# A change to a kernel

A Trainium2 kernel in raw Bass. Each change is traced through the code before it is run; then its result is given, and at the end why.

## The inputs

From the reference program:

~~~python
D_MODEL = 1024
BATCH = 1
SEQ = 256
DEPTH = 2
HEAD_DIM = 64
HEADS_PER_GROUP = 8
DILATION_GROUPS = ((128, 1), (512, 4), (2048, 16))
N_GROUPS = len(DILATION_GROUPS)
N_ATTN_HEADS = N_GROUPS * HEADS_PER_GROUP
QKV_WIDTH = N_ATTN_HEADS * HEAD_DIM
ATTN_OUT = HEADS_PER_GROUP * HEAD_DIM
CONV_WIDTH = D_MODEL
CONV_K = 3
D_FF = ((8 * D_MODEL // 3) + 127) // 128 * 128
IN_WIDTH = 3 * QKV_WIDTH + 3 * CONV_WIDTH + 2 * D_MODEL
NUM_BUCKETS = 32
MAX_DISTANCE = 2048
BLOCK = 128
N_SUB = 3
EPS = 1e-6
NEG_INF = -1e30
DEPTH_2 = 1
CHUNK = 64
N_HEADS = 16
N_KV_HEADS = 4
WINDOW = 128
WINDOW_CHUNKS = WINDOW // CHUNK
N_BUCKETS = 32
MAX_DISTANCE_2 = 128
LRU_WIDTH = D_MODEL
LRU_BLOCKS = 16
LRU_BLOCK = LRU_WIDTH // LRU_BLOCKS
CONV_WIDTH_2 = 4
LRU_C = 8.0
D_FF_2 = 2816
RMS_EPS = 1e-6
Q_W = N_HEADS * HEAD_DIM
KV_W = N_KV_HEADS * HEAD_DIM
IN_W = Q_W + 2 * KV_W + 2 * LRU_WIDTH
N_BRANCHES = 2
NEG_INF_2 = -1e30
_drawn_inputs = setup_inputs
def setup_inputs(seed=0):
    out = dict(first_inputs(seed))
    for name, value in second_inputs(seed + 1).items():
        if name != "x":
            out[name + "_2"] = value
    return out
def setup_inputs(seed=0):
    import zlib
    import numpy as np
    out = dict(_drawn_inputs(seed))
    spreads = {}
    factors = {'rg_a_b_2': 4.374, 'attn_sinks_2': 8.0, 'ffn2_post_g_2': 3.552}
    for name, (base, spread) in spreads.items():
        noise = np.random.default_rng([zlib.crc32(name.encode()), seed]).standard_normal(out[name].shape)
        drawn = base * np.exp(spread * noise) if base else spread * noise
        out[name] = __import__('jax').numpy.asarray(drawn.astype(out[name].dtype))
    for name, factor in factors.items():
        out[name] = (out[name] * factor).astype(out[name].dtype)
    return out
~~~

## The kernel

This version passes the check below. Parts that the changes do not touch are left out, as marked.

~~~python
import itertools
import math
from contextlib import ExitStack
import concourse.bass as bass
from concourse import mybir
F32 = mybir.dt.float32
F32R = mybir.dt.float32r
ALU = mybir.AluOpType
ACT = mybir.ActivationFunctionType
AX = mybir.AxisListType.X
P = 128
T = 256
D = 1024
KC = D // P
FF = 2816
UC = 256
# ... lines 17 to 19 left out
QKV = 1536
# ... lines 21 to 25 left out
BASE = [sum(UNITS[k] for k in STAGES[:s]) for s in range(len(STAGES))]
# ... lines 27 to 34 left out
TAIL_AT1, TAIL_AT2 = 30, 14
# ... lines 36 to 64 left out
    for s, kind in enumerate(STAGES):
# ... lines 66 to 86 left out
def ffn_ada(s):
# ... lines 88 to 91 left out
    units = [(p0, u) for u in range(u0, 12 if p1 > p0 else u1)] + [(p1, u) for u in range(u1 if p1 > p0 else 0)]
    units = iter(units)
# ... lines 94 to 102 left out
TAIL_ADA = (0, 1, 3, 5, 7, 9, 11)
# ... lines 104 to 137 left out
def build(nc, a, out):
    ctx = ExitStack()
    with ctx:
        def sb(name, shape, dt=F32, where=None):
            return (where or ctx).enter_context(nc.sbuf_tensor(name, shape, dt))
        def sem(name):
            return ctx.enter_context(nc.semaphore(name))
# ... lines 145 to 155 left out
        nl, nh = nn[:, 0, :, :], nn[:, 1, :, :]
        acc = sb("acc", [P, 3 * D])
        cH = sb("cH", [P, KC, T], F32R)
        cL = sb("cL", [P, KC, T], F32R)
        gate_b = sb("gate_b", [P, D])
        f1 = sb("f1", [P, 512])
        f2 = sb("f2", [P, 512])
        f3 = sb("f3", [P, 512])
        oH1 = sb("oH1", [P, 4, T], F32R)
        oL1 = sb("oL1", [P, 4, T], F32R)
        ident = sb("ident", [P, P])
        small = sb("small", [P, 8])
        ones, spare, eps, rinv, halves2 = small[:, 0:1], small[:, 1:2], small[:, 2:4], small[:, 4:6], small[:, 6:8]
# ... lines 169 to 183 left out
            S = sb("S", [P, 2, 768], F32, r)
# ... lines 185 to 203 left out
        with ExitStack() as r:
            q1 = sb("q1", [P, 12, T], F32, r)
            k1 = sb("k1", [P, 12, T], F32, r)
            v1 = sb("v1", [P, 2, QKV], F32, r)
        with ExitStack() as r:
# ... lines 209 to 215 stand in the diff
            with ExitStack() as rr:
                q2 = sb("q2", [P, KC, T], F32, rr)
                k2 = sb("k2", [P, 2, T], F32, rr)
                k2s = sb("k2s", [P, 2, T], F32, rr)
                v2 = sb("v2", [P, 2, T], F32, rr)
            with ExitStack() as rr:
                mH2 = sb("mH2", [P, KC, T], F32R, rr)
                mL2 = sb("mL2", [P, KC, T], F32R, rr)
                ya2 = sb("ya2", [P, 512], F32, rr)
                m322 = sb("m322", [P, 512], F32, rr)
# ... lines 226 to 237 left out
        def gate_home2(kind, j):
# ... lines 239 to 261 left out
        PA = ctx.enter_context(nc.psum_tensor("PA", [P, 1024], F32))
        PB = ctx.enter_context(nc.psum_tensor("PB", [P, 1024], F32))
        PC = ctx.enter_context(nc.psum_tensor("PC", [P, 2048], F32))
        prod = [PA[:, 0:512], PA[:, 512:1024], PC[:, 1536:2048]]
        both = [PA[:, :], PC[:, 0:1024], PC[:, 1024:2048]]
# ... lines 267 to 296 left out
        hi_done, lo_done, unit_done = sem("hi_done"), sem("lo_done"), sem("unit_done")
# ... lines 298 to 312 left out
        sc_done, sc_free = sem("sc_done"), sem("sc_free")
        lg_done, ex_done, t_done = sem("lg_done"), sem("ex_done"), sem("t_done")
        nm_done, pt_done, av_done = sem("nm_done"), sem("pt_done"), sem("av_done")
# ... lines 316 to 321 stand in the diff
        const_done, rowsT, vec_done, cs_done = sem("const_done"), sem("rowsT"), sem("vec_done"), sem("cs_done")
        lines_mm, lines_sb, lines_out = sem("lines_mm"), sem("lines_sb"), sem("lines_out")
# ... lines 324 to 335 left out
        win_v = a["w_in"].rearrange("l (k p) f -> l p k f", p=P)
        wco_v = a["w_conv_out"].rearrange("l (k p) f -> l p k f", p=P)
        wao_v = a["w_attn_out"].rearrange("l (k p) f -> l p k f", p=P)
        wo_v = a["w_o"].rearrange("l (k p) f -> l p k f", p=P)
# ... lines 340 to 343 left out
        win2_v = a["w_in_2"].rearrange("l (k p) f -> l p k f", p=P)
        wgate2_v = a["w_gate_2"].rearrange("l (k p) f -> l p k f", p=P)
# ... lines 346 to 365 stand in the diff
            return [(q2, hp, e * HD, k2 if kv % 2 == e else k2s, kv // 2, kv * HD)
                    for e in range(2)]
# ... lines 368 to 373 left out
        def d_ready(eng, s, t, h):
            if (t, h) == (1, 1):
                eng.wait_ge(unit_done, BASE[s] + UNITS[STAGES[s]])
# ... lines 377 to 380 left out
        def _(sp):
            def load(n, *srcs):
                if n >= 3:
                    sp.wait_ge(lo_done, n - 2)
                else:
                    sp.wait_ge(ada_p, n + 1)
                dst = raw[:, n % 3, :].rearrange("p (k f) -> p k f", k=srcs[0].shape[1])
                w = srcs[0].shape[2]
                if n < 2:
                    for g, src in enumerate(srcs):
                        sp.dma_start(dst[:, 0:2, g * w:(g + 1) * w], src[:, 0:2, :]).then_inc(raw_half[n], 16)
                    for g, src in enumerate(srcs):
                        sp.dma_start(dst[:, 2:4, g * w:(g + 1) * w], src[:, 2:4, :]).then_inc(raw_full[n], 16)
                    return
                for g, src in enumerate(srcs):
                    sp.dma_start(dst[:, :, g * w:(g + 1) * w], src).then_inc(raw_full[n % 3], 16)
# ... lines 397 to 400 left out
            def load_ada(unit):
                if unit is None:
                    return
                p, u = unit
                n = ada_no(p, u)
                src = ada_v[p // 3][:, :, (p % 3) * 3 * D + u * UC:(p % 3) * 3 * D + (u + 1) * UC]
                if n in TWICE:
                    if n == TWICE[0]:
                        sp.wait_ge(lines_out, LINES_OUT)
                    else:
                        sp.wait_ge(ada_used, TWICE[TWICE.index(n) - 1] + 1)
                    sp.dma_start(ada_b, src).then_inc(ada_full2, 16)
                    return
                if n == 0:
                    sp.wait_ge(ada_p, 4)
                else:
                    sp.wait_ge(ada_used, n - 1 if n - 1 in TWICE else n)
                sp.dma_start(raw[:, 3, :].rearrange("p (k f) -> p k f", k=KC), src).then_inc(raw_full[3], 16)
            def ffn(s, g_v, u_v, d_v):
# ... lines 420 to 432 left out
                load(b + down_unit(0), d_v[0])
                for i in range(NG - 2):
                    up(i + 2, 0)
                    if i:
                        load_ada(mid[i + 1])
                    up(i + 2, 1)
                    load_ada(end[i + 2])
# ... lines 440 to 451 stand in the diff
                b = BASE[s]
                for n in range(6):
                    e = n % 2
                    load(b + n, win_v[l][:, 4 * e:4 * e + 4, 2 * QKV + n // 2 * 512:2 * QKV + (n // 2 + 1) * 512])
                    if n == 3:
                        load_ada(mix_ada(s)[0])
                for n in range(12):
                    c = n % 2 * QKV + n // 2 * UC
                    load(b + 6 + n, win_v[l][:, :, c:c + UC])
                    if n in MIX_ADA:
                        load_ada(mix_ada(s)[MIX_ADA.index(n) + 1])
                for n in range(12):
                    c = 3 * QKV + n % 3 * D + n // 3 * UC
# ... lines 465 to 473 stand in the diff
                ffn(3 * l, wg_v[2 * l], wu_v[2 * l], wd_v[2 * l])
                mixer(3 * l + 1, l)
                ffn(3 * l + 2, wg_v[2 * l + 1], wu_v[2 * l + 1], wd_v[2 * l + 1])
            ffn(6, *[v[0] for v in ffn2_v[0]])
            for n, c in enumerate([5, 4, 0, 6, 1, 10, 7, 2, 11, 8, 3, 12, 9]):
                load(BASE[7] + n, win2_v[0][:, :, c * UC:(c + 1) * UC])
            load(BASE[7] + 13, wgate2_v[0][:, :, D:D + UC])
# ... lines 481 to 487 stand in the diff
                    sp.wait_ge(x_done, x_ready(8, t, h))
                    sp.dma_start(out[t * P:(t + 1) * P, h * 512:(h + 1) * 512], x[:, t, h * 512:(h + 1) * 512])\
# ... lines 490 to 492 left out
        def _(gp):
            gp.memset(ident[:, :], 0.0).then_inc(const_done, 1)
            gp.memset(ones[:, :], 1.0).then_inc(const_done, 1)
            gp.memset(eps[:, 0:1], EPS).then_inc(const_done, 1)
            gp.memset(eps[:, 1:2], 4 * EPS).then_inc(const_done, 1)
# ... lines 498 to 504 left out
            def load_gate(s):
# ... lines 506 to 512 left out
                gp.dma_start(gate_b[:, :], src.to_broadcast([P, D])).then_inc(gb_full, 16)
            gp.wait_ge(unit_done, 4)
            load_gate(0)
            gp.wait_ge(lines_sb, 1)
            for copy in range(COPIES):
                gp.wait_ge(unit_done, 4 + copy // 3)
# ... lines 519 to 544 left out
            for l in range(DEPTH):
                load_gate(3 * l + 1)
                gp.wait_ge(unit_done, BASE[3 * l + 1] + 10)
# ... lines 548 to 578 left out
        def _(act):
            A = nc.scalar.activation
            def split(n):
                act.wait_ge(raw_full[n % 3], RAW_FULL[n])
                if PREV[n] >= 0:
                    act.wait_ge(unit_done, finished(PREV[n]))
                A(parts_of(n)[0], raw_of(n), ACT.Copy).then_inc(hi_done, 1)
            def after(n):
                act.wait_ge(unit_done, finished(n))
            def ones_wide():
                A(ones_w[:, :], ident[:, :], ACT.Identity, scale=0.0, bias=1.0).then_inc(ones_rdy, 1)
            def gate_high(p):
                act.wait_ge(ada_used, ada_no(p, 11) + 1)
                A(gate_hi, acc[:, 2 * D:3 * D], ACT.Copy).then_inc(gate_h, 1)
            sums = itertools.count(1)
            def row_first(e, source, ready, k):
                E = STAT[e]
                ready(0)
                A(f2[:, :], source(0), ACT.Square, accum_out=rowsq[:, E, 0:1]).then_inc(sq_done, 1)
                act.wait_ge(sq_done, next(sums))
                A(rowsq[:, E, 2:3], rowsq[:, E, 0:1], ACT.Identity, scale=k / D,
                  bias=eps[:, (0 if k == 1.0 else 1):(1 if k == 1.0 else 2)]).then_inc(sq_done, 1)
                next(sums)
            def row_second(e, source, ready, k):
                E = STAT[e]
                ready(1)
                A(f2[:, :], source(1), ACT.Square, accum_out=rowsq[:, E, 1:2]).then_inc(sq_done, 1)
# ... lines 606 to 622 left out
            def apply(Aq, t, between=None):
# ... lines 624 to 630 left out
                def evict(c):
                    return A(ub[:, c, :], PC[:, t * D + c * P:t * D + (c + 1) * P], ACT.Identity,
                             scale=gain[:, c:c + 1], bias=(z8 if shift is None else shift)[:, c:c + 1])
# ... lines 634 to 791 left out
            def tail(s, at, units, banks, to_gate, gbias, mH, m32, n0, *per_chunk):
                b = BASE[s] + at
                for n, (kind, j) in enumerate(units):
                    last = n == len(units) - 1
                    if n < len(per_chunk):
                        per_chunk[n]()
                    if last:
                        split(b + n + 3)
                    after(b + n)
                    if kind == "yc" and not last:
                        split(b + n + 3)
                    if kind in ("ga", "gc"):
                        dst = to_gate(kind, j)
                        if gbias is None:
                            A(dst[:, :], banks[n], ACT.Tanh, scale=0.5).then_inc(sg_done, 1)
                        else:
                            for m in range(2):
                                c = gbias + (KC if kind == "ga" else 0) + 2 * j + m
                                i = A(dst[:, m * T:(m + 1) * T], banks[n][:, m * T:(m + 1) * T],
                                      ACT.Tanh, scale=0.5, bias=vec[:, c:c + 1])
                            i.then_inc(sg_done, 1)
                    elif kind == "yc":
                        act.wait_ge(m32_done, n0 + j + 1)
                        A(mH[:, 2 * j:2 * j + 2, :].rearrange("p c t -> p (c t)"), m32[:, :], ACT.Copy,
                          scale=0.5).then_inc(mH_done, 1)
                    if last:
                        split(b + n + 4)
                    elif kind != "yc":
                        split(b + n + 3)
                A(spare[:, :], eps[:, 0:1], ACT.Sqrt)
# ... lines 822 to 831 left out
            A(cs[:, :], PA[:, 512:512 + KC], ACT.Silu).then_inc(cs_done, 1)
# ... lines 833 to 869 left out
            A(lamk[:, 1, :], lamk[:, 0, :], ACT.Exp, scale=-1.0).then_inc(lam_a, 1)
            act.wait_ge(lam_a, 2)
            A(lamk[:, 2, :], lamk[:, 1, :], ACT.Ln, bias=1.0).then_inc(lam_a, 1)
            A(lamk[:, 3, :], vec[:, V_LAM:V_LAM + KC], ACT.Relu, scale=-1.0).then_inc(lam_a, 1)
# ... lines 874 to 887 left out
            def mixer(s, l):
# ... lines 889 to 897 left out
                for n in range(12):
                    after(b + 6 + n)
                    A((k1 if n % 2 else q1)[:, n // 2 * 2:n // 2 * 2 + 2, :],
                      both[n % 3].rearrange("p (c e t) -> p c e t", c=2, e=2)[:, :, 1, :], ACT.Copy).then_inc(qa_done, 1)
# ... lines 902 to 908 left out
                for j in range(4):
# ... lines 910 to 916 left out
                    A(f1[:, :], prod[0], ACT.Copy).then_inc(cv_act, 1)
                    split(c + 3)
                    after(c + 1)
                    A(f2[:, :], prod[1], ACT.Copy).then_inc(cv_act, 1)
# ... lines 921 to 923 left out
                    if j:
                        chunk_high(l * 4 + j - 1, j - 1, oH1)
                    after(c + 2)
                    split(c + 5)
                def last_weights():
                    pair_weights_out(l, 7)
# ... lines 930 to 938 stand in the diff
                def between():
                    split(BASE[s + 1] + 1)
# ... lines 941 to 961 left out
            A(k2[:, :, :].rearrange("p c t -> p (c t)"), prod[1], ACT.Copy).then_inc(kq_done, 1)
# ... lines 963 to 969 left out
            def gate2(dst, kind, j, o):
# ... lines 971 to 973 left out
                i.then_inc(sg_done, 1)
# ... lines 975 to 985 left out
            def lru(j, stage):
# ... lines 987 to 990 left out
                elif stage == 1:
                    act.wait_ge(lru_v, 6 * j + 3)
                    A(lt, lw, ACT.Sqrt).then_inc(lru_a, 1)
                else:
                    act.wait_ge(lru_v, 6 * j + 5)
                    A(cH[:, 2 * j:2 * j + 2, :].rearrange("p c t -> p (c t)"), lw, ACT.Copy).then_inc(cH_done, 1)
# ... lines 997 to 999 left out
            for hu in range(2 * len(SPREAD)):
                c, u = chunk_of(hu), hu // 2 - 1
                j, i = divmod(hu - 2, 6)
                if i == 4 and 0 <= j < 4:
# ... lines 1004 to 1006 left out
                    A(gl, prod[(1, 0, 1, 0)[j]], ACT.Copy).then_inc(gc_done, 1)
# ... lines 1008 to 1035 left out
            def last_chunks():
# ... lines 1037 to 1044 left out
        def _(dve):
            V = nc.vector
            def split(n):
                dve.wait_ge(hi_done, n + 1)
                h, l = parts_of(n)
                V.tensor_tensor(l, raw_of(n), h.bitcast(F32), ALU.subtract).then_inc(lo_done, 1)
# ... lines 1051 to 1062 left out
            def after(n):
                dve.wait_ge(unit_done, finished(n))
# ... lines 1065 to 1074 left out
            def ada(unit):
                if unit is None:
                    return
                n = ada_no(*unit)
                if n in TWICE:
                    dve.wait_ge(ada_full2, (TWICE.index(n) + 1) * 16)
                    ada_unit(unit[1] * UC, ada_b, ada_used)
                else:
                    dve.wait_ge(raw_full[3], ada_full(n) * 16)
                    ada_unit(unit[1] * UC, raw[:, 3, :].rearrange("p (k f) -> p k f", k=KC), ada_used)
# ... lines 1085 to 1164 left out
            def add_gated(s, t, halves=(0, 1)):
                for h in halves:
                    xh = x[:, t, h * 512:(h + 1) * 512]
# ... lines 1168 to 1174 left out
            def final_norm(t):
# ... lines 1176 to 1178 left out
                for h in range(2):
                    xh = x[:, t, h * 512:(h + 1) * 512]
# ... lines 1181 to 1189 left out
            def post_added(s, t, between=None):
# ... lines 1191 to 1193 left out
                for h, f in enumerate((f1, f3)):
                    xh = x[:, t, h * 512:(h + 1) * 512]
# ... lines 1196 to 1202 left out
            def change(s, early, midway, behind):
# ... lines 1204 to 1237 left out
                elif s == 6:
# ... lines 1239 to 1241 left out
                    dve.drain()
# ... lines 1243 to 1264 left out
            def ffn(s, fo, first=None):
# ... lines 1266 to 1280 left out
                def low_tile(i, t):
                    dve.wait_ge(hH_done, (fo * NG + i) * 2 + t + 1)
                    V.tensor_tensor(by_tile(hid(cL, i))[:, t], turned(i)[:, t], by_tile(hid(cH, i))[:, t].bitcast(F32),
                                    ALU.subtract).then_inc(hL_done, 1)
# ... lines 1285 to 1321 left out
            def logits(s):
# ... lines 1323 to 1330 left out
                V.tensor_tensor(logits2(s), SC.rearrange("p (g n) -> p g n", g=2)[:, :, 256 - w:257],
                                b[:, :, ::-1] if w == 256 else b[:, :, w::-1], ALU.add).then_inc(sc_free, 1)
                dve.drain()
                V.reduce_max(negm[:, s % 4, :], logits2(s), AX, negate=True).then_inc(lg_done, 1)
            def normalise(s):
# ... lines 1336 to 1338 left out
                dve.drain()
# ... lines 1340 to 1343 left out
            def pair_logits(l, n):
# ... lines 1345 to 1356 left out
                dve.drain()
                V.reduce_max(negm[:, n % 4, :], S1[:, :].rearrange("p (i k) -> p i k", i=2), AX, negate=True)\
                    .then_inc(lg_done, 1)
            def pair_normalise(l, n):
                dve.wait_ge(ex_done, l * PAIRS + n + 1)
                V.reciprocal(rinv[:, :], ssum[:, n % 4, :])
                dve.drain()
# ... lines 1364 to 1366 left out
                v_.then_inc(nm_done, 1)
            def chunk_low(n, c, oH, oL):
# ... lines 1369 to 1399 stand in the diff
                        V.scalar_tensor_tensor(mL[:, 2 * j:2 * j + 2, :].rearrange("p c t -> p (c t)"), m32[:, :], 0.5,
                                               mH[:, 2 * j:2 * j + 2, :].rearrange("p c t -> p (c t)").bitcast(F32),
                                               ALU.mult, ALU.subtract).then_inc(mL_done, 1)
                        dve.wait_ge(mL_done, n0 + j + 1)
                    if kind != "yc":
                        split(b + n + 3)
                split(b + len(units) + 3)
            dve.wait_ge(const_done, 8)
            V.tensor_tensor(halves2, ident[:, 0:33:32], ident[:, 64:97:32], ALU.add)
# ... lines 1409 to 1416 left out
            V.tensor_copy(vec[:, :], PA[:, 0:384]).then_inc(vec_done, 1)
# ... lines 1418 to 1426 left out
            dve.drain()
# ... lines 1428 to 1441 left out
            dve.drain()
# ... lines 1443 to 1445 left out
            def small_terms():
# ... lines 1447 to 1454 left out
                dve.drain().then_inc(lines_sb, 1)
                dve.wait_ge(lam_a, 4)
                V.tensor_scalar(lamk[:, 4, :], lamk[:, 1, :], 1.0, None, ALU.add)
                dve.drain()
                V.tensor_scalar(lamk[:, 5, :], lamk[:, 4, :], -1.0, None, ALU.add)
                dve.drain()
                V.tensor_tensor(lamk[:, 5, :], lamk[:, 1, :], lamk[:, 5, :], ALU.subtract)
                V.reciprocal(lamk[:, 0, :], lamk[:, 4, :])
                dve.drain()
                V.tensor_tensor(lamk[:, 5, :], lamk[:, 5, :], lamk[:, 0, :], ALU.mult)
                V.tensor_tensor(lamk[:, 2, :], lamk[:, 2, :], lamk[:, 3, :], ALU.add)
                dve.drain()
                V.tensor_tensor(lamk[:, 2, :], lamk[:, 2, :], lamk[:, 5, :], ALU.add)
                dve.drain()
# ... lines 1469 to 1471 left out
                dve.drain()
            def mixer(s, l):
                b = BASE[s]
                V.tensor_copy(cwl[:, :], vec[:, l * 24 + V_CONV:l * 24 + V_CONV + 24])
                for n in range(18):
                    if n == 12:
                        gates_in(s)
                    if n >= 6:
                        dve.wait_ge(qa_done, l * 12 + n - 5)
                        o = (k1 if n % 2 else q1)[:, (n - 6) // 2 * 2:(n - 6) // 2 * 2 + 2, :]
                        V.tensor_tensor(o, both[n % 3].rearrange("p (c e t) -> p c e t", c=2, e=2)[:, :, 0, :], o,
                                        ALU.add).then_inc(qk_done, 1)
# ... lines 1484 to 1490 left out
                def conv(j, taps):
                    for tap in taps:
                        if tap:
                            dve.drain()
# ... lines 1495 to 1504 left out
                    if taps[-1] == 2:
                        dve.drain()
                        V.tensor_tensor(f3[:, :], f3[:, :], f1[:, :], ALU.mult).then_inc(c32_done, 1)
# ... lines 1508 to 1512 left out
                def last_conv():
                    conv(3, (2,))
                    conv_low(3)
                def last_chunk():
                    chunk_low(l * 4 + 3, 3, oH1, oL1)
                for j in range(4):
# ... lines 1519 to 1529 left out
                    if j:
                        chunk_low(l * 4 + j - 1, j - 1, oH1, oL1)
                    after(c + 2)
                    dve.wait_ge(cv_act, (l * 4 + j + 1) * 2)
                    for m in range(2):
                        V.tensor_tensor(by_parity(m, 4), prod[2][:, m * T:(m + 1) * T].rearrange("p (e n) -> p e n", e=2),
                                        f2[:, m * T:(m + 1) * T].rearrange("p (e n) -> p e n", e=2), ALU.mult)
# ... lines 1537 to 1545 stand in the diff
                def early():
                    split(BASE[s + 1] + 1)
                    late()
                if s < 6:
                    change(s, nothing, late, behind)
                elif s == 6:
# ... lines 1552 to 1565 left out
            V.tensor_copy(m322[:, :], prod[0]).then_inc(v2_done, 1)
# ... lines 1567 to 1573 left out
            def lru(j, stage):
                if stage == 0:
# ... lines 1576 to 1580 left out
                    V.scalar_tensor_tensor(ig, ig, 1.0, xc, ALU.add, ALU.mult).then_inc(lru_v, 1)
                elif stage == 1:
                    dve.wait_ge(lru_a, 3 * j + 2)
                    V.tensor_tensor(lw, ra, ra, ALU.mult)
                    dve.drain()
                    V.scalar_tensor_tensor(lw, lw, 1.0, lt, ALU.add, ALU.mult).then_inc(lru_v, 1)
                elif stage == 2:
                    dve.wait_ge(lru_a, 3 * j + 3)
                    V.scalar_tensor_tensor(lt, lt, 0.5, ig, ALU.mult, ALU.mult).then_inc(lru_v, 1)
                    dve.drain()
# ... lines 1591 to 1593 left out
                    dve.drain()
                    dve.wait_ge(gl_done, j + 1)
                    V.tensor_tensor(lw, lw, gl, ALU.mult).then_inc(lru_v, 1)
                else:
                    dve.wait_ge(cH_done, 8 + j + 1)
                    V.tensor_tensor(cL[:, 2 * j:2 * j + 2, :].rearrange("p c t -> p (c t)"), lw,
                                    cH[:, 2 * j:2 * j + 2, :].rearrange("p c t -> p (c t)").bitcast(F32),
                                    ALU.subtract).then_inc(lru_v, 1)
            def conv2(j):
                after(b + 3 + 3 * j)
                V.tensor_copy(cpad[:, :, 4:4 + T], prod[1 - j % 2].rearrange("p (c t) -> p c t", c=2)).then_inc(cp_done, 1)
                dve.drain()
# ... lines 1606 to 1611 left out
            def taps2(j, taps):
                for tap in taps:
                    dve.drain()
# ... lines 1615 to 1620 left out
            for hu in range(2 * len(SPREAD)):
# ... lines 1622 to 1634 left out
                if i == 4 and 1 <= j < 4:
                    lru(j - 1, 3)
                    dve.drain()
# ... lines 1638 to 1642 left out
                    lru(j - 1, 2)
                if hu % 2 == 1 and u >= 0:
                    split(b + 6 + u)
# ... lines 1646 to 1653 stand in the diff
        def _(pe):
            MM = nc.tensor.matmul
            def arrive(n):
                pe.wait_ge(lo_done, n + 1)
            def mm3(o, n, c0, w, xh, xl, first, last):
                wh, wl = parts_of(n)
                MM(o, wh[:, c0:c0 + w], xl, start=first, stop=False, skip_group_check=True)
                MM(o, wl[:, c0:c0 + w], xh, start=False, stop=False, skip_group_check=True)
                return MM(o, wh[:, c0:c0 + w], xh, start=False, stop=last, skip_group_check=True)
            def tok3(o, n, c0, w, xh, xl, first, last):
                wh, wl = parts_of(n)
                MM(o, xl, wh[:, c0:c0 + w], start=first, stop=False, skip_group_check=True)
                MM(o, xh, wl[:, c0:c0 + w], start=False, stop=False, skip_group_check=True)
                return MM(o, xh, wh[:, c0:c0 + w], start=False, stop=last, skip_group_check=True)
            def need(Aq, t, k):
                pe.wait_ge(nl_done, ready_no(Aq, t, k // 2))
            def tile_of(v, k, t):
                return v[:, k, t * P:(t + 1) * P]
            def half(n, o, m, xh, xl, nk=KC, cw=UC):
                for kk in range(nk):
                    i = mm3(o[:, m * T:(m + 1) * T], n, kk * cw + m * P, P, xh[:, kk, :], xl[:, kk, :],
                            kk == 0, kk == nk - 1)
                return i
            def unit(n, o, xh, xl, nk=KC, cw=UC):
                arrive(n)
                for m in range(cw // P):
                    i = half(n, o, m, xh, xl, nk, cw)
                i.then_inc(unit_done, 1)
            def unit_both(n, o):
# ... lines 1683 to 1691 left out
                i.then_inc(unit_done, 1)
            def wide(n, o, kh, t, first, last, Aq=None, mid=None):
                halves = n in HALVED
                if halves:
                    pe.wait_ge(first_low, HALVED.index(n) + 1)
# ... lines 1697 to 1742 left out
            def ffn(s, fo, first=None):
                b = BASE[s]
                def up(i, kh, t, Aq=None, mid=None):
# ... lines 1746 to 1749 left out
                    if t:
                        m.then_inc(unit_done, 1)
# ... lines 1752 to 1758 left out
                def down(i, t, h):
# ... lines 1760 to 1765 left out
                    if (t, h) == (1, 1):
                        m.then_inc(unit_done, 1)
# ... lines 1768 to 1824 left out
            def logits(s):
# ... lines 1826 to 1828 left out
                for g, (qt, qc, p0, kt, kc, _) in enumerate(parts(s)):
                    c0 = g * 512 + 256 - w
# ... lines 1831 to 1833 left out
            def turn_weights(s):
# ... lines 1835 to 1839 left out
                for b in range(2 * nb):
                    c0 = b // nb * (w + 1) + b % nb * P
                    i = nc.tensor.transpose(PT[:, b * P:(b + 1) * P], S[:, s % 2, c0:c0 + P], ident[:, :])
                i.then_inc(t_done, 1)
            def attend2(s):
# ... lines 1845 to 1847 left out
                if s % 2 == 0 and s:
                    pe.wait_ge(ol_done, 8 + s // 2)
# ... lines 1850 to 1857 left out
            def pair_logits(l, n):
# ... lines 1859 to 1861 left out
                own = slice(e * P, (e + 1) * P)
# ... lines 1863 to 1882 left out
            def pair_attend(l, n):
                c, e = divmod(n, 2)
                pe.wait_ge(pt_done, l * PAIRS + n + 1)
                if e == 0 and c:
                    pe.wait_ge(ol_done, l * 4 + c)
                for j, (g, kb) in enumerate(BLOCKS[e]):
                    for i in range(2):
                        v0 = g * 512 + (2 * c + i) * HD
# ... lines 1891 to 1924 stand in the diff
                                     tile_of(mH, 2 * j + kk, t), tile_of(mL, 2 * j + kk, t),
                                     j == 0 and kk == 0, j == 3 and kk == 1)
                        if j == 3 and (t, h) != (1, 1):
# ... lines 1928 to 1934 stand in the diff
                    mod_rows(s + 1)
                for j in range(3):
# ... lines 1937 to 1944 left out
            MM(PA[:, 512:512 + KC], crow[:, :], ident[0:KC, 0:KC], start=True, stop=True).then_inc(c_turned, 1)
# ... lines 1946 to 1951 left out
            def ada_rows(n):
# ... lines 1953 to 1958 left out
                for k in range(4):
                    for q in range(4):
                        f, kk = q % 2, q // 2 * 4 + k
# ... lines 1962 to 1987 left out
            def mixer(s, l):
                b = BASE[s]
                def value(n, t, Aq=None, mid=None):
                    m = wide(b + n, pair(1 - n // 2 % 2)[:, t * 512:(t + 1) * 512], n % 2, t, n % 2 == 0, n % 2 == 1,
                             Aq, mid)
                    if t:
                        m.then_inc(unit_done, 1)
# ... lines 1995 to 2011 left out
                for j in range(4):
                    c = b + 18 + 3 * j
                    for u in range(3):
                        arrive(c + u)
                        if u == 2:
# ... lines 2017 to 2020 left out
                            if j:
                                pair_attend(l, 2 * j - 1)
                        half(c + u, prod[u], 0, nh, nl)
                        if u == 0:
                            if j == 0:
                                pe.wait_ge(qk_done, 12 * l + 11)
                            pair_logits(l, 2 * j)
                            if j:
# ... lines 2029 to 2046 stand in the diff
                mixer(3 * l + 1, l)
                ffn(3 * l + 2, 2 * l + 1)
            ffn(6, 4)
            b = BASE[7]
            def values2(t, Aq):
                arrive(b)
# ... lines 2053 to 2059 left out
            values2(1, 7).then_inc(unit_done, 1)
            unit(b + 1, prod[1], nh, nl)
            unit(b + 2, prod[2], nh, nl)
            def bank_free(u):
                if u == 0:
                    pe.wait_ge(kq_done, 1)
                elif u == 13:
                    pe.wait_ge(lru_a, 3 * 3 + 1)
                elif SPREAD[u - 2] == "c":
                    pe.wait_ge(cp_done, (u - 2) // 3 + 1)
                elif SPREAD[u - 2] == "q":
                    pe.wait_ge(kq_done, (u - 2) // 3 + 3)
# ... lines 2072 to 2078 stand in the diff
                if m == 0:
                    arrive(k)
                    if u != 1:
                        bank_free(u)
                for kk in range(KC):
                    i = mm3(o[:, m * T:(m + 1) * T], k, kk * UC + m * P, P, nh[:, kk, :], nl[:, kk, :],
                            kk == 0, kk == KC - 1)
                if m == 1:
                    i.then_inc(unit_done, 1)
# ... lines 2088 to 2112 left out
            def first_unit(k, o):
                pe.wait_ge(ol_done, 16)
                unit(k, o, oH2, oL2)
            def first_recurrent(k, o):
                arrive(k)
                for m in range(2):
                    for kk in range(KC):
                        if m == 0 and kk == 6:
                            pe.wait_ge(lru_v, 6 * 4)
# ... lines 2122 to 2128 stand in the diff
    def bucket1(dist):
        d = np.maximum(dist, 1).astype(np.float32)
        large = 16 + (np.log(d / 16) / np.log(2048 / 16) * 16).astype(np.int32)
# ... lines 2132 to 2134 left out
    for g, (window, dil) in enumerate(((128, 1), (512, 4), (2048, 16))):
# ... lines 2136 to 2161 left out
~~~

## The check

Each version is built for the chip and then run in the instruction-level simulator with its race detector on. The run must end, and the outputs must be finite and agree with the reference within bounds. A version can fail by a data race, a semaphore race, a deadlock, NaN or inf, wrong values, a read of memory that it has not written, or a refusal by the build. The simulator fills memory that was never written with NaN and refuses most reads of bytes that still belong to an earlier tile.

## Change 1, to the kernel above

~~~diff
--- before.py
+++ after.py
@@ -209,7 +209,7 @@
             mH1 = sb("mH1", [P, KC, T], F32R, r)
             mL1 = sb("mL1", [P, KC, T], F32R, r)
             ya1 = sb("ya1", [P, 1024], F32, r)
-            m321 = sb("m321", [P, 512], F32, r)
+            m321 = sb("m321", [P, 1024], F32, r)
         with ExitStack() as r:
             oH2 = sb("oH2", [P, KC, T], F32R, r)
             oL2 = sb("oL2", [P, KC, T], F32R, r)
@@ -316,6 +316,7 @@
         oh_done, ol_done = sem("oh_done"), sem("ol_done")
         cv_act, c32_done, cH_done = sem("cv_act"), sem("c32_done"), sem("cH_done")
         sg_done, m32_done = sem("sg_done"), sem("m32_done")
+        y_done, mt_done = sem("y_done"), sem("mt_done")
         mH_done, mL_done = sem("mH_done"), sem("mL_done")
         c_full, c_turned = sem("c_full"), sem("c_turned")
         in_full, rel_full, ones_rdy = sem("in_full"), sem("rel_full"), sem("ones_rdy")
@@ -346,20 +347,16 @@
         wlru_v = a["w_lru_out_2"].rearrange("l (k p) f -> l p k f", p=P)
         wao2_v = a["w_attn_out_2"].rearrange("l (k p) f -> l p k f", p=P)
         wo2_v = a["w_o_2"].rearrange("l (k p) f -> l p k f", p=P)
-        TAIL1 = [("ga", 0), ("ga", 1), ("ya", 0), ("gc", 0), ("yc", 0), ("gc", 1), ("yc", 1),
-                 ("ga", 2), ("ga", 3), ("ya", 1), ("gc", 2), ("yc", 2), ("gc", 3), ("yc", 3)]
+        TAIL1 = [(kind, b, kh) for b in range(2)
+                 for kind, kh in (("ga", 0), ("ga", 1), ("ya", 0), ("gc", 0), ("gc", 1), ("yc", 0), ("yc", 1))]
+        HOME1 = {("ga", 0): PA, ("ya", 0): PB, ("gc", 0): PC[:, 0:1024], ("yc", 0): PC[:, 1024:2048],
+                 ("ga", 1): PA, ("ya", 1): PC[:, 1024:2048], ("gc", 1): PC[:, 0:1024], ("yc", 1): PB}
+        TURNED1 = [o[:, :].rearrange("p (c t q) -> p c t q", c=4, t=2) for o in (PB, PA)]
         TAIL2 = [(k, j) for j in range(4) for k in ("ga", "gc", "ya", "yc")]
         TAIL2 = TAIL2[:2] + TAIL2[4:5] + TAIL2[2:4] + TAIL2[5:]
-        def tail_banks(tail, wide):
-            n, out_ = 0, []
-            for kind, j in tail:
-                if kind == "ya" and wide:
-                    out_.append(PC[:, 0:1024])
-                else:
-                    out_.append(prod[n % 3])
-                    n += 1
-            return out_
-        BANK1, BANK2 = tail_banks(TAIL1, True), tail_banks(TAIL2, False)
+        def tail_banks(tail):
+            return [prod[n % 3] for n in range(len(tail))]
+        BANK2 = tail_banks(TAIL2)
         def parts(s):
             hp = s // 2
             kv = hp // 2
@@ -440,12 +437,10 @@
                     load(b + down_unit(i + 1), d_v[i + 1])
                 load(b + down_unit(NG - 1), d_v[NG - 1])
                 load_ada(mid[NG - 1])
-            def tail(s, at, units, srcs, wo, ada):
+            def tail(s, at, units, srcs, wo):
                 for n, (kind, j) in enumerate(units):
                     view, c0, w = srcs[kind]
                     load(BASE[s] + at + n, view[:, :, c0 + j * w:c0 + (j + 1) * w])
-                    if ada and n - 4 in TAIL_ADA[:-1]:
-                        load_ada((ada, 6 + TAIL_ADA.index(n - 4)))
                 for j in range(4):
                     load(BASE[s] + at + len(units) + j, wo[:, 2 * j:2 * j + 2, :])
             def mixer(s, l):
@@ -465,9 +460,15 @@
                     load(b + 18 + n, win_v[l][:, :, c:c + UC])
                     if n + 12 in MIX_ADA:
                         load_ada(mix_ada(s)[MIX_ADA.index(n + 12) + 1])
-                tail(s, TAIL_AT1, TAIL1,
-                     {"ga": (win_v[l], 3 * QKV + 4 * D, UC), "ya": (wao_v[l], 0, 512),
-                      "gc": (win_v[l], 3 * QKV + 3 * D, UC), "yc": (wco_v[l], 0, UC)}, wo_v[l], s + 1)
+                srcs = {"ga": (win_v[l], 3 * QKV + 4 * D), "ya": (wao_v[l], 0), "gc": (win_v[l], 3 * QKV + 3 * D),
+                        "yc": (wco_v[l], 0)}
+                for n, (kind, e, kh) in enumerate(TAIL1):
+                    view, c0 = srcs[kind]
+                    load(b + TAIL_AT1 + n, view[:, 4 * kh:4 * kh + 4, c0 + e * 512:c0 + (e + 1) * 512])
+                    if n - 4 in TAIL_ADA[:-1]:
+                        load_ada((s + 1, 6 + TAIL_ADA.index(n - 4)))
+                for j in range(4):
+                    load(b + 44 + j, wo_v[l][:, 2 * j:2 * j + 2, :])
             for n in range(4):
                 first_load(n)
             for l in range(DEPTH):
@@ -481,7 +482,7 @@
             load(BASE[7] + 14, win2_v[0][:, :, 13 * UC:14 * UC])
             tail(7, TAIL_AT2 + 1, TAIL2[1:],
                  {"ga": (wgate2_v[0], D, UC), "ya": (wao2_v[0], 0, UC), "gc": (wgate2_v[0], 0, UC),
-                  "yc": (wlru_v[0], 0, UC)}, wo2_v[0], None)
+                  "yc": (wlru_v[0], 0, UC)}, wo2_v[0])
             ffn(8, *[v[0] for v in ffn2_v[1]])
             for t in range(2):
                 for h in range(2):
@@ -930,9 +931,26 @@
                     conv_high(3)
                 def last_chunk():
                     chunk_high(l * 4 + 3, 3, oH1)
-                gates = {0: f1, 1: f2, 2: f1, 3: f2}
-                tail(s, TAIL_AT1, TAIL1, BANK1, lambda kind, j: gates[j] if kind == "ga" else f3, None,
-                     mH1, m321, l * 4, last_weights, last_chunk)
+                def merged_high(e, t):
+                    act.wait_ge(mt_done, l * 4 + 2 * e + t + 1)
+                    A(mH1[:, 4 * e:4 * e + 4, t * P:(t + 1) * P], TURNED1[e][:, :, t], ACT.Copy, scale=0.5).then_inc(mH_done, 1)
+                b = b + TAIL_AT1
+                for n, (kind, e, kh) in enumerate(TAIL1):
+                    if n == 0:
+                        last_weights()
+                    elif n == 1:
+                        last_chunk()
+                    after(b + n)
+                    split(b + n + 3)
+                    if kind in ("ga", "gc") and kh == 1:
+                        A((ya1 if kind == "ga" else m321)[:, :], HOME1[kind, e][:, :], ACT.Tanh, scale=0.5).then_inc(sg_done, 1)
+                    if n == 7:
+                        merged_high(0, 0)
+                        merged_high(0, 1)
+                merged_high(1, 0)
+                merged_high(1, 1)
+                split(b + 17)
+                A(spare[:, :], eps[:, 0:1], ACT.Sqrt)
                 act.wait_ge(ol_done, 4 * l + 4)
                 ones_wide()
             def ffn_between(s):
@@ -1369,31 +1387,23 @@
                 dve.wait_ge(oh_done, n + 1)
                 V.tensor_tensor(oL[:, c, :], OB, oH[:, c, :].bitcast(F32), ALU.subtract)\
                     .then_inc(ol_done, 1)
-            def tail(s, at, units, banks, to_gate, mH, mL, m32, ya, wide, n0, sg0, ada_, *per_chunk):
+            def tail(s, at, units, banks, to_gate, mH, mL, m32, ya, n0, sg0, *per_chunk):
                 sgn = sg0
                 b = BASE[s] + at
                 for n, (kind, j) in enumerate(units):
                     if n < len(per_chunk):
                         per_chunk[n]()
-                    if ada_ is not None and n in TAIL_ADA:
-                        ada((ada_, 5 + TAIL_ADA.index(n)))
                     after(b + n)
                     if kind in ("ga", "gc"):
                         sgn = sgn + 1
                     elif kind == "ya":
                         dve.wait_ge(sg_done, sgn)
-                        if wide:
-                            for e in range(2):
-                                V.scalar_tensor_tensor(ya[:, e * 512:(e + 1) * 512], to_gate("ga", e)[:, :], 1.0,
-                                                       banks[n][:, e * 512:(e + 1) * 512], ALU.add, ALU.mult)
-                        else:
-                            V.scalar_tensor_tensor(ya[:, :], to_gate("ga", j)[:, :], 1.0, banks[n], ALU.add, ALU.mult)
+                        V.scalar_tensor_tensor(ya[:, :], to_gate("ga", j)[:, :], 1.0, banks[n], ALU.add, ALU.mult)
                     else:
                         dve.wait_ge(sg_done, sgn)
                         V.scalar_tensor_tensor(m32[:, :], to_gate("gc", j)[:, :], 1.0, banks[n], ALU.add, ALU.mult)
                         dve.drain()
-                        e = (j % 2) if wide else 0
-                        V.tensor_tensor(m32[:, :], m32[:, :], ya[:, e * 512:(e + 1) * 512], ALU.add)\
+                        V.tensor_tensor(m32[:, :], m32[:, :], ya[:, :], ALU.add)\
                             .then_inc(m32_done, 1)
                         split(b + n + 3)
                         dve.wait_ge(mH_done, n0 + j + 1)
@@ -1537,9 +1547,49 @@
                     dve.drain()
                     conv(j, (0, 1))
                     split(c + 5)
-                gates = {0: f1, 1: f2, 2: f1, 3: f2}
-                tail(s, TAIL_AT1, TAIL1, BANK1, lambda kind, j: gates[j] if kind == "ga" else f3,
-                     mH1, mL1, m321, ya1, True, l * 4, l * 8, s + 1, last_conv, last_chunk)
+                def own(v, t):
+                    return v[:, t * 512:(t + 1) * 512]
+                def attended(e, t):
+                    V.scalar_tensor_tensor(own(ya1, t), own(ya1, t), 1.0, own(HOME1["ya", e], t), ALU.add, ALU.mult)
+                def merged(e, t):
+                    V.scalar_tensor_tensor(own(m321, t), own(m321, t), 1.0, own(HOME1["yc", e], t), ALU.add, ALU.mult)
+                    dve.drain()
+                    V.tensor_tensor(own(m321, t), own(m321, t), own(ya1, t), ALU.add).then_inc(m32_done, 1)
+                def merged_low(e, t):
+                    dve.wait_ge(mH_done, l * 4 + 2 * e + t + 1)
+                    h = slice(4 * e, 4 * e + 4), slice(t * P, (t + 1) * P)
+                    V.scalar_tensor_tensor(mL1[:, h[0], h[1]], TURNED1[e][:, :, t], 0.5, mH1[:, h[0], h[1]].bitcast(F32),
+                                           ALU.mult, ALU.subtract).then_inc(mL_done, 1)
+                b = b + TAIL_AT1
+                for n, (kind, e, kh) in enumerate(TAIL1):
+                    if n == 0:
+                        last_conv()
+                    elif n == 1:
+                        last_chunk()
+                    if n in TAIL_ADA:
+                        ada((s + 1, 5 + TAIL_ADA.index(n)))
+                    if n == 13:
+                        dve.wait_ge(sg_done, l * 4 + 4)
+                        dve.wait_ge(y_done, l * 2 + 2)
+                        merged(1, 0)
+                    after(b + n)
+                    if kind == "ya":
+                        dve.wait_ge(sg_done, l * 4 + 2 * e + 1)
+                        attended(e, 0)
+                        attended(e, 1)
+                    if n == 6:
+                        dve.wait_ge(sg_done, l * 4 + 2)
+                        merged(0, 0)
+                        merged(0, 1)
+                    if n == 13:
+                        merged(1, 1)
+                    split(b + n + 3)
+                    if n == 7:
+                        merged_low(0, 0)
+                        merged_low(0, 1)
+                merged_low(1, 0)
+                merged_low(1, 1)
+                split(b + 17)
             def nothing():
                 pass
             def ffn_change(s, late, behind):
@@ -1646,8 +1696,7 @@
             def last_chunks():
                 lru(3, 3)
                 split(b + 19)
-            tail(7, TAIL_AT2 + 3, TAIL2[3:], BANK2[3:], gate_home2, mH2, mL2, m322, ya2, False, 8, 19, None,
-                 last_chunks)
+            tail(7, TAIL_AT2 + 3, TAIL2[3:], BANK2[3:], gate_home2, mH2, mL2, m322, ya2, 8, 11, last_chunks)
             wo_change(7, lambda: split(BASE[8] + 2))
             ffn_change(8, ffn(8, 5), nothing)
         @block.tensor
@@ -1891,34 +1940,65 @@
                         m = MM(OB[i * HD:(i + 1) * HD, e * P:(e + 1) * P], v1[:, kb, v0:v0 + HD],
                                pT1[:, (4 * i + j) * P:(4 * i + j + 1) * P], start=j == 0, stop=j == 3, skip_group_check=True)
                 m.then_inc(av_done, 1)
-            def tail(s, at, units, banks, oH, oL, wide_, first_units, nka, taken, first_yc=None):
+            def tail(s, at, units, banks, oH, oL, first_units, taken, first_yc):
                 for n, (kind, j) in enumerate(units):
                     k = BASE[s] + at + n
                     if n < len(first_units):
                         first_units[n](k, banks[n])
                     elif kind in ("ga", "gc"):
                         unit(k, banks[n], nh, nl)
-                    elif kind == "ya" and wide_:
-                        arrive(k)
-                        for m in range(4):
-                            for kk in range(nka):
-                                if m == 0 and kk in (0, nka - 1):
-                                    pe.wait_ge(ol_done, taken - (1 if kk == 0 else 0))
-                                i = mm3(banks[n][:, m * T:(m + 1) * T], k, kk * 512 + m * P, P, oH[:, kk, :], oL[:, kk, :],
-                                        kk == 0, kk == nka - 1)
-                        i.then_inc(unit_done, 1)
                     elif kind == "ya":
                         pe.wait_ge(ol_done, taken)
-                        unit(k, banks[n], oH, oL, nk=nka)
-                    elif j == 0 and first_yc is not None:
+                        unit(k, banks[n], oH, oL)
+                    elif j == 0:
                         first_yc(k, banks[n])
                     else:
                         unit(k, banks[n], cH, cL)
+            def tail1(s, l, mids):
+                def bank_free(kind, e, t):
+                    if (kind, e) == ("ga", 0):
+                        pe.wait_ge(cv_act, l * 8 + 7 + t)
+                    elif (kind, e) == ("ga", 1):
+                        pe.wait_ge(sg_done, l * 4 + 1)
+                    elif (kind, e) == ("ya", 1):
+                        pe.wait_ge(m32_done, l * 4 + t + 1)
+                    elif (kind, e) == ("gc", 1):
+                        pe.wait_ge(sg_done, l * 4 + 2)
+                    elif (kind, e) == ("yc", 1):
+                        pe.wait_ge(mL_done, l * 4 + 2)
+                for n, (kind, e, kh) in enumerate(TAIL1):
+                    k = BASE[s] + TAIL_AT1 + n
+                    arrive(k)
+                    for t in range(2):
+                        if t and n < len(mids):
+                            mids[n]()
+                        if kh == 0:
+                            bank_free(kind, e, t)
+                        for kk in range(4):
+                            if kind == "ya" and (e, t) == (0, 0) and kk in (0, 3):
+                                pe.wait_ge(ol_done, l * 4 + (3 if kk == 0 else 4))
+                            xh, xl = {"ya": (oH1, oL1), "yc": (cH, cL)}.get(kind, (nh, nl))
+                            c = 4 * kh + kk
+                            i = tok3(HOME1[kind, e][:, t * 512:(t + 1) * 512], k, kk * 512, 512, tile_of(xh, c, t),
+                                     tile_of(xl, c, t), c == 0, c == (3 if kind == "ya" else 7))
+                        if kind == "yc" and kh == 1 and t == 0:
+                            i.then_inc(y_done, 1)
+                    i.then_inc(unit_done, 1)
+                    if n == 7:
+                        turn_merged(l, 0, 0)
+                        turn_merged(l, 0, 1)
+            def turn_merged(l, e, t):
+                pe.wait_ge(m32_done, l * 4 + 2 * e + t + 1)
+                if e:
+                    pe.wait_ge(sg_done, l * 4 + 3)
+                for c in range(4):
+                    i = nc.tensor.transpose(TURNED1[e][:, c, t], m321[:, t * 512 + c * P:t * 512 + (c + 1) * P], ident[:, :])
+                i.then_inc(mt_done, 1)
             def out_proj(s, mH, mL, n0):
                 b = BASE[s] + UNITS[STAGES[s]] - 4
                 def part(j, t):
                     arrive(b + j)
-                    pe.wait_ge(mL_done, n0 + j + 1)
+                    pe.wait_ge(mL_done, n0 + (2 * (j // 2) + t if s < 6 else j) + 1)
                     for h in range(2):
                         for kk in range(2):
                             m = tok3(PC[:, t * D + h * 512:t * D + (h + 1) * 512], b + j, kk * D + h * 512, 512,
@@ -1928,7 +2008,11 @@
                             m.then_inc(d_done, 1)
                     if t:
                         m.then_inc(unit_done, 1)
+                if s < 6:
+                    pe.wait_ge(sg_done, n0 + 4)
                 for j in range(4):
+                    if s < 6 and j < 2:
+                        turn_merged(n0 // 4, 1, j)
                     part(j, 0)
                 pe.wait_ge(m32_done, n0 + 4)
                 if s < 5:
@@ -2029,18 +2113,10 @@
                                 pair_turn(l, 2 * j - 1)
                                 pair_attend(l, 2 * j - 2)
                         half(c + u, prod[u], 1, nh, nl).then_inc(unit_done, 1)
-                def last_turn(k, o):
-                    arrive(k)
-                    half(k, o, 0, nh, nl)
+                def last_turn():
                     pair_turn(l, 7)
                     pair_attend(l, 6)
-                    half(k, o, 1, nh, nl).then_inc(unit_done, 1)
-                def last_attend(k, o):
-                    arrive(k)
-                    half(k, o, 0, nh, nl)
-                    pair_attend(l, 7)
-                    half(k, o, 1, nh, nl).then_inc(unit_done, 1)
-                tail(s, TAIL_AT1, TAIL1, BANK1, oH1, oL1, True, (last_turn, last_attend), 4, l * 4 + 4)
+                tail1(s, l, (last_turn, lambda: pair_attend(l, 7)))
                 out_proj(s, mH1, mL1, l * 4)
             for l in range(DEPTH):
                 ffn(3 * l, 2 * l, None if l else bias_lines)
@@ -2072,7 +2148,7 @@
                 elif SPREAD[u - 2] == "g":
                     pe.wait_ge(gc_done, (u - 2) // 3 + 1)
                 else:
-                    pe.wait_ge(sg_done, 17)
+                    pe.wait_ge(sg_done, 9)
             for hu in range(2 * len(SPREAD)):
                 u, m = divmod(hu, 2)
                 k, o = b + 3 + u, prod[(u + 1) % 2 if u < 13 else 2]
@@ -2122,7 +2198,7 @@
                         i = mm3(o[:, m * T:(m + 1) * T], k, kk * UC + m * P, P, cH[:, kk, :], cL[:, kk, :],
                                 kk == 0, kk == KC - 1)
                 i.then_inc(unit_done, 1)
-            tail(7, TAIL_AT2 + 3, TAIL2[3:], BANK2[3:], oH2, oL2, False, (first_unit,), KC, 16, first_recurrent)
+            tail(7, TAIL_AT2 + 3, TAIL2[3:], BANK2[3:], oH2, oL2, (first_unit,), 16, first_recurrent)
             out_proj(7, mH2, mL2, 8)
             ffn(8, 5)
 def _bias_tables(np):
~~~

### Trace

1. Hunks in order.
   - `m321` grows from 512 to 1024 columns.
   - Semaphores `y_done` and `mt_done` are added.
   - `TAIL1` becomes 14 units (kind, e, kh). `HOME1` places them in PA, PB and PC. `TURNED1` views PB and PA. `BANK1` goes.
   - SP loads `[4 chunks, 512]` weight pieces. The ada loads move inline.
   - ACT has a new inline tail: tanh into `ya1`/`m321`, and `merged_high`.
   - DVE has a new inline tail: `attended`, `merged`, `merged_low`. Tail 7's sg0 goes from 19 to 11.
   - PE gets `tail1`, `turn_merged`, a new `mL_done` index in `out_proj`, new mids, and a wait of 9 in place of 17.

2. Space. The block before holds `q1`, `k1`, `v1` at 12 KiB each. The next holds `mH1` 8, `mL1` 8, `ya1` 4 and `m321` now 4, so 24 KiB. Relative to the same start, `m321` ends where `v1` begins. Does it damage `v1`, which `pair_attend(l, 7)` still reads? No: it covers only `k1`. ACT writes `ya1` after unit 1, and PE issued the last pair logits before the tail. Matmuls complete in program order (the Trainium skill, TensorE page), so `unit_done` covers those reads.

3. Weights and shapes. For gc, e=1, kh=1, the load takes chunks 4..7 and columns 3*QKV+3*D+512..+1024, which is 4*512 = 2048 values. `tok3` reads at `kk * 512` with activation chunk 4*kh+kk. `ya` has 4 chunks, stop at c=3; the others stop at c=7. Each output is one 512-column bank. start is set only at c=0, so kh=1 accumulates. Inside n=0 and n=1 the mids target the turn and attend banks.

4. Counts.
   - `sg_done` has four tanh per layer, so 8 after two layers. The old 16 gave 19 and 17, so 11 and 9 follow.
   - `m32_done`, `mH_done` and `mL_done` rise by 4 per layer as before, and `out_proj(7, ..., 8)` stands.
   - `y_done` rises at n=6 and n=13, two per layer. DVE waits for l*2+2.
   - Units stay at 14. The last split is b+17 on both engines; the earlier ones run b+3 to b+16, following conv's b+2.

5. Homes, first trips. ga0 writes PA after `cv_act` l*8+7+t: 7 frees `prod[0]`, 8 frees `prod[1]`. ya0 writes PB at n=2. The old ya wrote PC[0:1024] under the same early `ol_done` 4l+3, so OB is not there. Is OB in PB? Its definition is left out. Two score banks, eight 128-column turned blocks (two banks) and OB must fit in five banks beside `prod`, which makes PC[1024:1536] the natural place, but this is inference. With it, yc0 at n=5 follows `ol_done` 4, and DVE's product of `prod[2]` precedes that chunk_low on its queue.

6. Homes, middle and last. ga1 (n=7) waits sg 1, tanh of PA. ya1 (n=9) in PC[1024:2048] waits m32 t+1, after `merged(0, t)` read that bank. gc1 (n=10) waits sg 2. `turn_merged(l, 0, t)` writes PB after m32, by which time DVE has read ya0. yc1 (n=12) waits mL 2, after both lows read PB. At n=13 `merged(1, 0)` reads PB[0:512] after `y_done` while PE fills PB[512:1024], another bank. Each reuse has its wait.

7. SBUF reuse. ACT overwrites `ya1` at n=8 and `m321` at n=11. Have DVE's merges and PE's transposes finished? `merged_high(0, 0)` and `(0, 1)` at n=7 wait `mt_done` 1 and 2, and each transpose waited `m32_done`. Both readers are past. In layer 1 the same chain holds through `mt_done` 4.

8. Same-engine order on DVE. `merged` has a drain between its two instructions. `ya1` from `attended` is read four units later, with splits between. `merged_low` takes one PSUM input and one SBUF input, which is legal. `merged_high` has shape [128, 4, 128] on both sides.

9. Bank sharing in `TURNED1`. The view "(c t q)" puts tile t at columns c*256+t*128, so both tiles lie in both banks. `merged_high(0, 0)` waits only `mt_done` 1 while PE may already write t=1, and `merged_low(0, 0)` may overlap `merged_high(0, 1)`. The bytes are disjoint. On silicon the Trainium skill's PSUM page calls two engines in one bank and quadrant a collision. Does the check flag it? The passing ffn has the closely matching form: `low_tile(i, t)` reads `turned(i)[:, t]` after a per-tile `hH_done`, leaving ACT free to read the other tile. `turned` itself is left out, so this stays a risk rather than a proof.

10. `out_proj`. PE waits sg 4, freeing PC[0:1024] from gc1. `turn_merged(l, 1, 0)` and `(l, 1, 1)` write PA after sg 3. `part(0, 0)` waits mL 1, `part(2, 0)` mL 3, `part(2, 1)` mL 4, matching e=j//2. Can a later PE write reach PA while `merged_low(1, 1)` reads it, as before `mod_rows` only mL 3 was awaited? `part(3, 0)` does `arrive` on unit 44+3 = 47, and DVE's `split(b + 17)`, also 47, is issued after `merged_low(1, 1)`. That split waits `hi_done`, issued by ACT after `merged_high(1, 1)`. PA is free by then.

11. Deadlock. `part(0, 0)` and `part(1, 0)` need splits 44 and 45, done at n=11 and 12, before the last turns are awaited. The turns need m32 3 and 4, where 4 follows unit 13, already issued. At n=7 DVE has made m32 1 and 2 at n=6, so PE turns, ACT makes mH, DVE makes mL: no cycle. `last_weights` runs on ACT before `after(b)`, and PE's turn lies inside unit 0 as before; attend 7 likewise lies inside unit 1.

12. Rebinding. `b = b + TAIL_AT1` changes what closures such as `conv` or `conv_high` would see if they use `b`. Those bodies are left out; the printed ones use `l`, `s` or `BASE`. No failure can be shown.

13. Layout. `merged` is token-major. The transpose of columns c*128 of tile t lands at `mH1[:, 4*e+c, t*P...]`, scaled by 0.5, which is what `out_proj` reads. nh, oH1 and cH share column order, since the old tail added them column by column.

14. The riskiest access is the two-tile sharing of PB and PA in `TURNED1`. `mt_done` and `mH_done` order its bytes, though not its banks. The path to PA is closed by `arrive` on 47. The printed lines show no byte left unordered and no wrong count, so the forecast is a pass, with doubt over bank granularity and the unseen closures.

Verdict before the run: it passes the check (chance of passing: 71 in 100).

### Result

The version failed with a data race.

~~~text
PsumBankConflict: PSUM bank conflict (core 0): Activation READ(PB) and the earlier PE WRITE(PB) both use PSUM bank 2, partitions 0-31, and nothing orders them: the earlier instruction is PE instruction #2570 and engine Activation is only synchronized with PE instructions through #2568.
Prior Instruction I-10248 :  PE Matmult out=[dt.float32@PB_set+384:[[1024, 128], [1, 128]]] in=[dt.float32@ident_set:[[128, 128], [1, 128]], dt.float32@m321_set+640:[[1024, 128], [1, 128]]] start_tensor_calc=True stop_tensor_calc=True is_transpose=True tile_size=(128, 128) tile_position=(0, 0) 
Current Instruction I-1814 : ACT Activation wait:S[mt_done]>=1 out=[dt.float32r@mH1_set:[[2048, 128], [256, 4], [1, 128]]] in=[dt.float32@PB_set:[[1024, 128], [256, 4], [1, 128]], 0, 0.5, 0] func=ActivationFunctionType.Copy  update:S[mH_done]++1
~~~

## Trying a fix

Step 9 found it. The Activation READ(PB) with `mt_done` >= 1 is `merged_high(0, 0)`; the prior Matmult, PB+384 from m321+640, is `turn_merged(l, 0, 1)` with c=1. Both use bank 2. `TURNED1` needs one bank per tile, for PB and PA alike.

~~~diff
--- before.py
+++ after.py
@@ -352,5 +352,5 @@
         HOME1 = {("ga", 0): PA, ("ya", 0): PB, ("gc", 0): PC[:, 0:1024], ("yc", 0): PC[:, 1024:2048],
                  ("ga", 1): PA, ("ya", 1): PC[:, 1024:2048], ("gc", 1): PC[:, 0:1024], ("yc", 1): PB}
-        TURNED1 = [o[:, :].rearrange("p (c t q) -> p c t q", c=4, t=2) for o in (PB, PA)]
+        TURNED1 = [o[:, :].rearrange("p (t c q) -> p c t q", t=2, c=4) for o in (PB, PA)]
         TAIL2 = [(k, j) for j in range(4) for k in ("ga", "gc", "ya", "yc")]
         TAIL2 = TAIL2[:2] + TAIL2[4:5] + TAIL2[2:4] + TAIL2[5:]
~~~

Tile t now fills columns t*512 to t*512+511, one bank. `mt_done` frees that bank for ACT and `mH_done` passes it to DVE, while the other tile uses the other bank. Writer and both readers share the view, so values, counts and space stay. The same view cures PA in `out_proj`. What remains is a later fault hidden by this one, in left-out waits on `sg_done` or in `mod_rows`. Chance of passing: 83 in 100.

The patched version passed the check.

The run confirms that one bank per tile cures the fault in the simulator; the patched version was not run on a chip. No wait is added, and ACT may still read tile 0 while PE turns tile 1, so the patch gives up nothing. The message names only PB. That PA in `out_proj` had the same fault is read from the code, and the same line gives each of its tiles a bank of its own. No run tested a single hunk of the change alone.

## Why change 1 failed

The PSUM page of the Trainium skill decides the case: two engines may not be in one bank and quadrant at once, even at disjoint columns. On a chip, overlapping accesses raise `PSUM_COLLISION`, and a colliding read mostly returns wrong data (not run). Before the change the tail took `mH` from `m32` in SBUF, with no transpose through PSUM, so this pair of accesses did not exist.

The trace in hindsight. Step 9 stood on the fault. It worked out that "both tiles lie in both banks", saw that `merged_high(0, 0)` waits only for `mt_done` 1, and cited the collision rule. It then let the matter go because the ffn's `low_tile` has "the closely matching form". That assumed a bank layout for `turned(i)` which was never established; a per-tile wait is safe where each tile has its own bank, so the likeness of the code proved nothing about `TURNED1`.

The printed lines sufficed: the rearrange string, `i.then_inc(mt_done, 1)` once per tile, and the two adjacent `turn_merged` calls with no wait for `mH_done` between them. Tile 1's own wait, `m32_done`, can already be met, since DVE runs `merged(0, 0)` and `merged(0, 1)` back to back.

Step 14 repeated the error by counting ordered bytes as enough, though it wrote "though not its banks". Step 6's "Each reuse has its wait" went too far for `turn_merged(l, 0, t)`: it checked that write only against DVE's read of ya0, and not tile 1's write against ACT's read of tile 0.

To carry over. When a change splits a PSUM handoff between engines into per-tile signals, compute which 2 KiB banks and 32-partition quadrants each tile's strided view touches, and require that every other engine's access to the same bank and quadrant is ordered, even where the bytes are disjoint.
